# A change to a kernel

A Trainium2 kernel in Tile. Each change is traced through the code before it is run; then its result is given, and at the end why.

## The inputs

From the reference program:

~~~python
D_MODEL = 1024
BATCH = 1
SEQ = 1024
DEPTH = 1
HGRN_EXPAND = 128
HGRN_WIDTH = D_MODEL
HGRN_HEADS = HGRN_WIDTH // HGRN_EXPAND
HGRN_HEAD_V = HGRN_WIDTH // HGRN_HEADS
HGRN_CHUNK = 16
POOL_WINDOWS = (2, 4, 8, 16)
POOL_GROUPS = len(POOL_WINDOWS)
POOL_WIDTH = D_MODEL
POOL_GROUP_DIM = POOL_WIDTH // POOL_GROUPS
D_FF = 4 * D_MODEL
IN_COLS = 4 * HGRN_WIDTH + POOL_WIDTH + 2 * D_MODEL
DEEPNORM_ALPHA = (2.0 * DEPTH) ** 0.25
DEEPNORM_BETA = (8.0 * DEPTH) ** -0.25
LN_EPS = 1e-5
RMS_EPS = 1e-6
kernel_name = "hgrn2_multiscale_pool_gated_hybrid_deepnorm"
_drawn_inputs = setup_inputs
def setup_inputs(seed: int = 0) -> dict:
    key = jax.random.key(seed)
    ks = jax.random.split(key, 15)
    f32 = jnp.float32
    nrm = lambda k, s: jax.random.normal(k, s, f32)
    return {
        "x": nrm(ks[0], (BATCH, SEQ, D_MODEL)),
        "w_in": nrm(ks[1], (DEPTH, D_MODEL, IN_COLS)) * D_MODEL ** -0.5,
        "lb_logits": nrm(ks[2], (DEPTH + 1, HGRN_WIDTH)) * 0.5,
        "hgrn_norm_g": 1.0 + 0.05 * nrm(ks[3], (DEPTH, HGRN_WIDTH)),
        "w_a": nrm(ks[4], (DEPTH, HGRN_WIDTH, D_MODEL)) * HGRN_WIDTH ** -0.5,
        "w_pool": nrm(ks[5], (DEPTH, POOL_GROUPS, POOL_GROUP_DIM, POOL_GROUP_DIM)) * POOL_GROUP_DIM ** -0.5,
        "pool_scale": 1.0 + 0.05 * nrm(ks[6], (DEPTH, POOL_WIDTH)),
        "w_out": nrm(ks[7], (DEPTH, D_MODEL, D_MODEL)) * (D_MODEL ** -0.5) * DEEPNORM_BETA,
        "ln1_g": 1.0 + 0.05 * nrm(ks[8], (DEPTH, D_MODEL)),
        "ln1_b": 0.02 * nrm(ks[9], (DEPTH, D_MODEL)),
        "w_up": nrm(ks[10], (DEPTH, D_MODEL, D_FF)) * D_MODEL ** -0.5,
        "w_down": nrm(ks[11], (DEPTH, D_FF, D_MODEL)) * (D_FF ** -0.5) * DEEPNORM_BETA,
        "ln2_g": 1.0 + 0.05 * nrm(ks[12], (DEPTH, D_MODEL)),
        "ln2_b": 0.02 * nrm(ks[13], (DEPTH, D_MODEL)),
    }
def setup_inputs(seed=0):
    import zlib
    import numpy as np
    out = dict(_drawn_inputs(seed))
    spreads = {}
    factors = {'lb_logits': 6.24, 'hgrn_norm_g': 8.0, 'pool_scale': 4.593, 'ln1_b': 2.727, 'ln2_b': 2.755}
    for name, (base, spread) in spreads.items():
        noise = np.random.default_rng([zlib.crc32(name.encode()), seed]).standard_normal(out[name].shape)
        drawn = base * np.exp(spread * noise) if base else spread * noise
        out[name] = __import__('jax').numpy.asarray(drawn.astype(out[name].dtype))
    for name, factor in factors.items():
        out[name] = (out[name] * factor).astype(out[name].dtype)
    return out
~~~

## The kernel

This version passes the check below. Parts that the changes do not touch are left out, as marked.

~~~python
import math
from contextlib import ExitStack, nullcontext
import concourse.bass as bass
import concourse.tile as tile
from concourse import mybir
from concourse.masks import make_identity
from concourse._compat import with_exitstack
F32 = mybir.dt.float32
F32R = mybir.dt.float32r
U32 = mybir.dt.uint32
AF = mybir.ActivationFunctionType
ALU = mybir.AluOpType
_TC = dict(schedule_with_timeline_sim=True)
P = 128
S = 1024
D = 1024
FF = 4096
KT = D // P
HEADS = 8
HALF = 512
CH = HALF // P
SUB = 16
# ... lines 23 to 28 stand in the diff
RMS_EPS = 1e-6
QSCALE = float(P) ** -0.5
PSUM = bass.MemoryType.PSUM
# ... lines 32 to 50 left out
):
    nc = tc.nc
    V, A, G, PE = nc.vector, nc.scalar, nc.gpsimd, nc.tensor
    x2, out2 = x[0], out[0]
    w_in, w_a, w_out, w_up, w_down, w_pool = (
        t[0] for t in (w_in, w_a, w_out, w_up, w_down, w_pool)
    )
    const = ctx.enter_context(tc.tile_pool(name="const", bufs=1))
    pp = ctx.enter_context(tc.tile_pool(name="pp", bufs=4, space=PSUM))
    hd = ctx.enter_context(tc.tile_pool(name="hd", bufs=1, space=bass.MemoryType.DRAM))
    stat = ctx.enter_context(tc.tile_pool(name="stat", bufs=1))
# ... lines 62 to 70 stand in the diff
        return f"{s}_{seq[0]}"
    def act_tile():
        return act.tile([P, 2, HALF], F32R, tag="act", name=nm("act"))
    def ps_tile(tag="pj", bufs=4):
# ... lines 75 to 95 stand in the diff
            PE.matmul(ps, wh, xh, start=i == 0, stop=False)
            PE.matmul(ps, wh, xl, start=False, stop=False)
            PE.matmul(ps, wl, xh, start=False, stop=i == n - 1)
    def split_act(src):
        t = act_tile()
        hi, lo = t[:, 0], t[:, 1]
# ... lines 102 to 107 stand in the diff
    G.memset(cmask, 1.0)
    G.affine_select(
        out=cmask, in_=cmask, compare_op=ALU.is_ge, fill=0.0, base=0,
        pattern=[[1, P]], channel_multiplier=-1,
    )
    eps_rms = const.tile([P, 1], F32, name="eps_rms")
    G.memset(eps_rms, RMS_EPS)
    eps_ln = const.tile([P, 1], F32, name="eps_ln")
    G.memset(eps_ln, LN_EPS)
# ... lines 117 to 153 stand in the diff
    e01 = const.tile([P, 16], F32, name="e01")
    V.tensor_max(lb, prm[:, 0:8], prm[:, 8:16])
    V.tensor_sub(e01[:, 0:8], prm[:, 0:8], lb)
    V.tensor_sub(e01[:, 8:16], prm[:, 8:16], lb)
    A.activation(e01, e01, AF.Exp)
    V.tensor_add(lb, e01[:, 0:8], e01[:, 8:16])
# ... lines 160 to 246 stand in the diff
            T2 = T.rearrange("p (b e) -> p b e", e=2)
            p32 = small("p32", [P, CH, 4])
            p32f = p32.rearrange("p c b -> p (c b)")
            G.tensor_mul(p32f, T2[:, :, 0], T2[:, :, 1])
# ... lines 251 to 263 left out
            G.tensor_copy(ek[:, :, 1], p64[:, :, 1])
            G.tensor_mul(ek[:, :, 0], p64[:, :, 1], p32[:, :, 1])
            V.tensor_mul(q, q, fd)
            kc = tt("tD")
# ... lines 268 to 292 stand in the diff
                PE.transpose(pt[:, c * P : (c + 1) * P], ke[:, c * P : (c + 1) * P], ident)
            ket = tt("tH")
# ... lines 295 to 301 stand in the diff
                if state is None and c == 0:
                    V.tensor_copy(o, ds[:, 0:P])
                else:
                    prev = state[:, 3 * P :] if c == 0 else st[:, (c - 1) * P : c * P]
                    V.scalar_tensor_tensor(o, prev, dec[:, c : c + 1], ds[:, c * P : (c + 1) * P], ALU.mult, ALU.add)
            sc = ps_tile("hg", 2)
# ... lines 308 to 317 left out
            for c in range(CH):
                for b in (0, 2):
                    lo = c * P + b * 32
                    PE.matmul(
# ... lines 322 to 328 stand in the diff
            )
            o = ps_tile("hg", 2)
# ... lines 331 to 337 stand in the diff
            ss = small("ss", [P, CH])
            on = tt("tH")
            for c in range(CH):
                w = slice(c * P, (c + 1) * P)
# ... lines 342 to 344 left out
            for c in range(CH):
                w = slice(c * P, (c + 1) * P)
                A.activation(on[:, w], o[:, w], AF.Copy, scale=ss[:, c : c + 1])
            pt = ps_tile("tr", 2)
# ... lines 349 to 453 stand in the diff
        mv = stat.tile([P, 4], F32, tag="lmv", name=nm("lmv"), bufs=4)
        mean, rstd = mv[:, 0:1], mv[:, 2:3]
        V.bn_aggr(mv[:, 0:2], st)
        A.activation(rstd, mv[:, 1:2], AF.Sqrt, bias=eps_ln)
        if fast:
            parts = [slice(i, i + D // fast) for i in range(0, D, D // fast)]
# ... lines 460 to 466 left out
        V.tensor_scalar(mv[:, 3:4], mean, rstd, -1.0, ALU.mult, ALU.mult)
        A.activation(t, t, AF.Identity, bias=mv[:, 3:4], scale=rstd)
        V.tensor_mul(t, t, gamma)
# ... lines 470 to 541 stand in the diff
                r[t] = rows.tile([P, D], F32, tag="rows", name=nm("r"))
                st1[t] = stat_tile()
                nc.sync.dma_start(out=r[t], in_=x2[t * P : (t + 1) * P, :])
            ps = ps_tile()
# ... lines 546 to 557 left out
        for cc in range(2):
            for t in range(CH):
                mix(t, cc)
        first_tokens()
        for t in range(CH, 8):
            for cc in range(2):
# ... lines 564 to 583 stand in the diff
    def down_rows(b, out):
        rows_of = w_down[b * M * 2 * P : (b + 1) * M * 2 * P, :].rearrange("(n s p) c -> s p n c", s=2, p=P)
        def load(s, n, behind):
# ... lines 587 to 589 left out
    with tc.tile_pool(name="up", bufs=1, side="right", reuse_waits="tile") as up:
        n_c = [0]
        def c_tile():
# ... lines 593 to 599 stand in the diff
                w_load[:] = [nc.sync.dma_start(
                    out=t.rearrange("p k n c -> p k (n c)"),
                    in_=w_up[kh * HALF : (kh + 1) * HALF, i * 2 * P : (i + 1) * 2 * P].rearrange("(k p) c -> p k c", p=P),
                )]
                raw += [t[:, :, 0], t[:, :, 1]]
            return raw
        def w_part(src):
            return split(src, lambda: up.tile([P, CH, P], F32R, tag="w", name=nm("w"), bufs=12))
        def w_diff(a, b):
            t = up.tile([P, CH, P], F32, tag="t", name=nm("t"), bufs=3)
            V.tensor_sub(t, a, b)
            return t
        def copied(ps):
            t = c_tile()
            A.copy(t, ps)
            return t
        def added(a, ps):
            V.tensor_add(a, a, ps)
            return a
        def relu2(t, src):
            A.activation(t, src, AF.Relu)
# ... lines 621 to 649 stand in the diff
                nc.sync.dma_start(out=hid[i][slot], in_=t)
            s1 = c_tile()
            V.tensor_add(s1, h21, h22)
# ... lines 653 to 657 left out
            s2 = c_tile()
            V.tensor_sub(s2, s1, h11)
            put(2, s2)
            s4 = c_tile()
# ... lines 662 to 669 left out
        t1, t2 = f(act_tile()), [f(act_tile()) for _ in range(2)]
# ... lines 671 to 693 left out
        banks = [[ps_tile() for _ in range(CH)], [ps_tile(tag, 2) for tag in ("hg", "hg", "tr", "tr")]]
        ws = ws0
        def step(b, name, slot, chain, fresh):
            ops = []
            for g in range(2):
# ... lines 699 to 701 left out
                b11, b12, b21, b22 = quarters(ws, g)
# ... lines 703 to 710 left out
                src = dict(p1=b11, p2=b21, p7=t2[g], p6=t2[g], p4=t2[g], p5=t1, p3=b22)[name]
                ops.append((*parts(hh, hl, h), *parts(wh, wl, src)))
            for c in range(CH):
                ps = banks[1 - chain][c]
                w = slice(c * P, (c + 1) * P)
                for n in range(M):
                    hh, hl, wh, wl = (t[:, n % 2] for t in ops[n // 2])
                    PE.matmul(ps, hh[:, w], wh, start=fresh and n == 0, stop=False, skip_group_check=True)
                    PE.matmul(ps, hh[:, w], wl, start=False, stop=False, skip_group_check=True)
                    PE.matmul(ps, hl[:, w], wh, start=False, stop=n == M - 1, skip_group_check=True)
                yield c, ps
# ... lines 722 to 728 stand in the diff
        done = list(step(0, name, slot, chain, fresh))
        load_y(0)
        for c, ps in done:
            add_to(c, nh, ps)
    def last_norm(t):
# ... lines 734 to 744 left out
        parts = [slice(i, i + D // n) for i in range(0, D, D // n)]
# ... lines 746 to 752 left out
    dr = ctx.enter_context(tc.tile_pool(name="dr", bufs=1, side="right", reuse_waits="tile"))
    hf.append(dr.tile([P, 2, HALF], F32, tag="hf", name=nm("hf")))
    load_y(1)
    for b in range(NBLK):
        if b:
            ws = ws_nxt
        last = b == NBLK - 1
        for i, (name, slot, chain, fresh, (u, nh)) in enumerate(steps):
            if b == 0 and i == 0:
                continue
            if i == 2 and not last:
                ws_nxt = [(fw if b % 2 else dr).tile([P, M, D], F32, tag="draw", name=nm("draw"), bufs=2) for _ in range(2)]
                draws = down_rows(b + 1, ws_nxt)
# ... lines 766 to 772 stand in the diff
                if last and t == CH - 1 and name in ("p3", "p2"):
                    if name == "p3":
# ... lines 775 to 783 left out
def kernel(**inputs):
# ... lines 785 to 791 left out
    for name in _INS:
        a = _np.ascontiguousarray(inputs[name])
        arrays[f"in_{name}_dram"] = a
        args.append(nc.dram_tensor(f"in_{name}_dram", a.shape, _mybir.dt.from_np(a.dtype), kind="ExternalInput").ap())
    for i, (shape, dtype) in enumerate(_OUTS):
        dt = _mybir.dt.from_np(_np.dtype(dtype))
        args.append(nc.dram_tensor(f"out_{i}_dram", shape, dt, kind="ExternalOutput").ap())
# ... lines 799 to 803 left out
~~~

## The check

Each version is built for the chip and then run in the instruction-level simulator with its race detector on. The run must end, and the outputs must be finite and agree with the reference within bounds. A version can fail by a data race, a semaphore race, a deadlock, NaN or inf, wrong values, a read of memory that it has not written, or a refusal by the build. The simulator fills memory that was never written with NaN and refuses most reads of bytes that still belong to an earlier tile. Tile gives a tile its slot at its first write; tiles of one tag take their slots in the order in which the code first writes them, while other ready work may be reordered; a deadlock over slots is found when the kernel is built. The race detector takes semaphore waits and drains, with what follows from them, as order. Queue order serves between TensorE's matmuls and transposes, except in the row-tile case below; on another engine it does not order a compute instruction's write after an earlier compute instruction's read, whatever the distance. It also counts as data races, when nothing orders them, two engines on one PSUM bank and 32-partition quadrant, reads included; two matmuls from different row tiles of one tiling mode into one bank and quadrant; and two Pool instructions in which different Q7 cores both read or both write the same 16 partitions, the cores being counted from each operand's start partition. A wait on an engine's compute instruction covers its earlier compute instructions. Most reads of SBUF or PSUM bytes last written under another tensor's name are refused, padding included.

## Change 1, to the kernel above

~~~diff
--- before.py
+++ after.py
@@ -23,6 +23,8 @@
 NB = HALF // SUB
 HALO = 16
 LINE = 16
+NW = 12
+PRIO = 60
 WINDOWS = (2, 4, 8, 16)
 ALPHA = 2.0 ** 0.25
 LN_EPS = 1e-5
@@ -62,9 +64,7 @@
     pad = ctx.enter_context(tc.tile_pool(name="pad", bufs=1, side="right"))
     G.memset(pad.tile([P, 24], F32, name="pad_top"), 0.0)
     rows_scope, w_scope = ExitStack(), ExitStack()
-    act = ctx.enter_context(tc.tile_pool(name="act", bufs=21))
-    rows = rows_scope.enter_context(tc.tile_pool(name="rows", bufs=8, side="right"))
-    wp = w_scope.enter_context(tc.tile_pool(name="wp", bufs=3, side="right"))
+    act = ctx.enter_context(tc.tile_pool(name="act", bufs=28))
     seq = [0]
     def nm(s):
         seq[0] += 1
@@ -75,21 +75,6 @@
         return pp.tile([P, HALF], F32, tag=tag, name=nm("ps_" + tag), bufs=bufs)
     def f(t):
         return t.bitcast(F32)
-    def load_weight(src, shape, pool=None, tag="", bufs=3, urgent=True, tile_tag=None):
-        n = shape[0] * shape[1]
-        pool = pool or wp
-        with tc.high_priority() if urgent else nullcontext():
-            raw = wp.tile([P, 1024], F32, tag="raw", name=nm("raw"), bufs=2)
-            hi = pool.tile([P, 1024], F32R, tag=tile_tag or tag + "wh", name=nm("wh"), bufs=None if tile_tag else bufs)
-            lo = pool.tile([P, 1024], F32R, tag=tile_tag or tag + "wl", name=nm("wl"), bufs=None if tile_tag else bufs)
-            nc.sync.dma_start(out=raw[:, :n].rearrange("p (a b) -> p a b", b=shape[1]), in_=src)
-            A.copy(hi[:, :n], raw[:, :n])
-            V.tensor_sub(lo[:, :n], raw[:, :n], f(hi[:, :n]))
-        return tuple(t[:, :n].rearrange("p (a b) -> p a b", b=shape[1]) for t in (hi, lo))
-    def load_cols(src, c0, kt=KT, ncols=P, **kw):
-        return load_weight(src[:, c0 : c0 + ncols].rearrange("(k p) c -> p k c", p=P), (kt, ncols), **kw)
-    def load_rows(src, r0, **kw):
-        return load_weight(src[r0 : r0 + P, :].rearrange("p (k c) -> p k c", c=HALF), (2, HALF), **kw)
     def mm3(ps, terms):
         n = len(terms)
         for i, (wh, wl, xh, xl) in enumerate(terms):
@@ -102,6 +87,14 @@
         A.copy(hi, src)
         V.tensor_sub(lo, src, f(hi))
         return hi, lo
+    def split(src, tile_of):
+        hi, lo = tile_of(), tile_of()
+        A.copy(hi, src)
+        V.tensor_sub(lo, src, f(hi))
+        return hi, lo
+    def split_into(t, src):
+        A.copy(t[:, 0], src)
+        V.tensor_sub(t[:, 1], src, f(t[:, 0]))
     ident = const.tile([P, P], F32, name="ident")
     make_identity(nc, ident)
     cmask = const.tile([P, P], F32, name="cmask")
@@ -117,37 +110,120 @@
     inv_n = const.tile([P, HALO], F32, name="inv_n")
     for i in range(HALO):
         G.memset(inv_n[:, i : i + 1], 1.0 / (i + 1))
-    xh = [[None] * KT for _ in range(2)]
-    xl = [[None] * KT for _ in range(2)]
-    def split_x(u, rt, th, tl, step=CH, banks=False):
-        for k in range(KT):
-            t = act_tile()
-            th[u][k], tl[u][k] = t[:, 0], t[:, 1]
-        for c0 in range(0, CH, step):
-            w = slice(c0 * P, (c0 + step) * P)
-            for k in range(KT):
-                ps = ps_tile("hg" if k % 2 and banks else "tr", 2)
-                for c in range(c0, c0 + step):
-                    PE.transpose(ps[:, c * P : (c + 1) * P], rt[c][:, k * P : (k + 1) * P], ident)
-                A.copy(th[u][k][:, w], ps[:, w])
-                V.tensor_sub(tl[u][k][:, w], ps[:, w], f(th[u][k][:, w]))
-    rt = []
-    for t in range(8):
-        rt.append(rows.tile([P, D], F32, tag="rows", name=nm("xr")))
-        nc.sync.dma_start(out=rt[t], in_=x2[t * P : (t + 1) * P, :])
-        if t == 0:
-            early = {D: load_cols(w_in, D, urgent=False)}
-    split_x(0, rt[:CH], xh, xl, 2, True)
-    early[0] = load_cols(w_in, 0, urgent=False)
-    split_x(1, rt[CH:], xh, xl, CH, True)
-    prm_r = f(act_tile())[0:32, 0, 0:P]
-    nc.sync.dma_start(out=prm_r[0:16, :], in_=lb_logits.rearrange("l (j p) -> (l j) p", p=P))
-    nc.sync.dma_start(out=prm_r[16:24, :], in_=hgrn_norm_g[0].rearrange("(j p) -> j p", p=P))
-    nc.sync.dma_start(out=prm_r[24:32, :], in_=pool_scale[0].rearrange("(j p) -> j p", p=P))
-    prm = const.tile([P, 32], F32, name="prm")
-    ps = ps_tile("tr", 2)
-    PE.transpose(ps[:, 0:32], prm_r, ident[0:32, 0:32])
-    V.tensor_copy(prm, ps[:, 0:32])
+    r = [None] * 8
+    xp = {name: [None] * CH for name in ("a11", "a12", "a22", "s1", "s2", "s3", "s4")}
+    def transposed_parts(tiles, off, name, kp, tag):
+        ps = ps_tile(tag, 2)
+        for c in range(CH):
+            PE.transpose(ps[:, c * P : (c + 1) * P], tiles[c][:, off + kp * P : off + (kp + 1) * P], ident)
+        xp[name][kp] = act_tile()
+        split_into(xp[name][kp], ps)
+    def row_sums(t):
+        a11, a12 = r[t - CH][:, :HALF], r[t - CH][:, HALF:]
+        a21, a22 = r[t][:, :HALF], r[t][:, HALF:]
+        s1 = s1_rows[t - CH]
+        V.tensor_add(s1, a21, a22)
+        V.tensor_sub(a21, a11, a21)
+        V.tensor_sub(a11, s1, a11)
+        V.tensor_sub(a12, a12, a11)
+    def first_tokens(names=("a11", "a12")):
+        for name in names:
+            for kp in range(CH):
+                transposed_parts(r[:CH], HALF if name == "a12" else 0, name, kp, "tr")
+    def second_tokens(order):
+        where = dict(s2=(r[:CH], 0), s3=(r[CH:], 0), s1=(s1_rows, 0), a22=(r[CH:], HALF), s4=(r[:CH], HALF))
+        for i, name in enumerate(order):
+            tiles, off = where[name]
+            with tc.high_priority(None if i == 0 else -60 * i):
+                for kp in range(CH):
+                    transposed_parts(tiles, off, name, kp, "hg" if kp % 2 and i < 2 else "tr")
+    def prod(ps, w, name, first):
+        wh, wl = w
+        for k in range(CH):
+            th, tl = xp[name][k][:, 0], xp[name][k][:, 1]
+            PE.matmul(ps, wh[:, k], th, start=first and k == 0, stop=False, skip_group_check=True)
+            PE.matmul(ps, wh[:, k], tl, start=False, stop=False, skip_group_check=True)
+            PE.matmul(ps, wl[:, k], th, start=False, stop=k == CH - 1, skip_group_check=True)
+    def w_raw(src, c1, c2):
+        raw = []
+        for kh in range(2):
+            t = wq.tile([P, CH, 2, P], F32, tag="raw", name=nm("raw"), bufs=2)
+            rows_of = src[kh * HALF : (kh + 1) * HALF, :].rearrange("(k p) c -> p k c", p=P)
+            for n, c in enumerate((c1, c2)):
+                nc.sync.dma_start(out=t[:, :, n], in_=rows_of[:, :, c : c + P])
+            raw += [t[:, :, 0], t[:, :, 1]]
+        return raw
+    def w_tile():
+        return wq.tile([P, CH, P], F32R, tag="w", name=nm("w"), bufs=NW)
+    def w_part(src):
+        return split(src, w_tile)
+    def w_diff(a, b):
+        t = wq.tile([P, CH, P], F32, tag="t", name=nm("t"), bufs=2)
+        V.tensor_sub(t, a, b)
+        return t
+    def c_tile():
+        return ca.tile([P, HALF], F32, tag="c", name=nm("c"))
+    def pair(src, c1, c2, rooms, takes, pz_tag="pj"):
+        b11, b12, b21, b22 = w_raw(src, c1, c2)
+        pa, pc, pz = ps_tile(), ps_tile(), ps_tile(pz_tag, 4 if pz_tag == "pj" else 2)
+        def copied(room, ps):
+            c = room()
+            A.copy(c, ps)
+            return c
+        def added(c, ps):
+            V.tensor_add(c, c, ps)
+            return c
+        prod(pa, w_part(b11), "a11", True)
+        c11 = copied(rooms[0], pa)
+        prod(pc, w_part(b21), "a12", True)
+        t2 = w_diff(b22, b12)
+        prod(pz, w_part(t2), "s3", True)
+        with tc.high_priority(PRIO):
+            takes[0](added(c11, pc))
+            c22 = copied(rooms[2], pz)
+        V.tensor_add(t2, t2, b11)
+        prod(pa, w_part(t2), "s2", False)
+        with tc.high_priority(PRIO):
+            c21 = copied(rooms[1], pa)
+        V.tensor_sub(t2, b21, t2)
+        t1 = w_diff(b12, b11)
+        prod(pa, w_part(t1), "s1", False)
+        prod(pz, w_part(t2), "a22", False)
+        with tc.high_priority(PRIO):
+            takes[3](added(c22, pa))
+        prod(pa, w_part(b22), "s4", False)
+        with tc.high_priority(PRIO):
+            takes[2](added(c21, pz))
+            takes[1](pa)
+    one = const.tile([P, 1], F32, name="one")
+    G.memset(one, 1.0)
+    ca = ctx.enter_context(tc.tile_pool(name="ca", bufs=4, reuse_waits="tile"))
+    s1_rows = [c_tile() for _ in range(CH)]
+    wq = w_scope.enter_context(tc.tile_pool(name="wq", bufs=1, side="right", reuse_waits="tile"))
+    with tc.tile_pool(name="xr", bufs=8, side="right", reuse_waits="tile") as xr:
+        for t in range(8):
+            r[t] = xr.tile([P, D], F32, tag="xr", name=nm("xr"))
+        def load_x(t, i):
+            w = slice(i * HALF, (i + 1) * HALF)
+            nc.sync.dma_start(out=r[t][:, w], in_=x2[t * P : (t + 1) * P, w])
+        for i in range(2):
+            for t in range(CH):
+                load_x(t, i)
+        for t in range(CH, 8):
+            for i in range(2):
+                load_x(t, i)
+        first_tokens()
+        for t in range(CH, 8):
+            row_sums(t)
+        second_tokens(("s3", "s2", "s1", "a22", "s4"))
+        prm_r = xr.tile([32, P], F32, tag="prm", name="prm_r", bufs=1)
+        nc.scalar.dma_start(out=prm_r[0:16, :], in_=lb_logits.rearrange("l (j p) -> (l j) p", p=P))
+        nc.scalar.dma_start(out=prm_r[16:24, :], in_=hgrn_norm_g[0].rearrange("(j p) -> j p", p=P))
+        nc.scalar.dma_start(out=prm_r[24:32, :], in_=pool_scale[0].rearrange("(j p) -> j p", p=P))
+        prm = const.tile([P, 32], F32, name="prm")
+        ps = ps_tile("tr", 2)
+        PE.transpose(ps[:, 0:32], prm_r, ident[0:32, 0:32])
+        V.tensor_copy(prm, ps[:, 0:32])
     g_col, pscale = prm[:, 16:24], prm[:, 24:32]
     lb = const.tile([P, 8], F32, name="lb")
     one_lb = const.tile([P, 8], F32, name="one_lb")
@@ -160,87 +236,131 @@
     V.reciprocal(lb, lb)
     V.tensor_mul(lb, lb, e01[:, 0:8])
     V.tensor_scalar(one_lb, lb, -1.0, 1.0, ALU.mult, ALU.add)
-    with tc.tile_pool(name="tmp", bufs=1, side="right") as tmp:
+    def dram(name, width=HALF):
+        return hd.tile([P, width], F32, tag=name, name=name)
+    od = [[dram(f"o{h}_{u}") for u in range(2)] for h in range(HEADS)]
+    gad = [[dram(f"ga{j}_{u}") for u in range(2)] for j in range(8)]
+    gbd = [[dram(f"gb{j}_{u}") for u in range(2)] for j in range(8)]
+    pvd = [dram(f"pv{j}", S) for j in range(8)]
+    pod = [[dram(f"po{j}_{u}") for u in range(2)] for j in range(8)]
+    with tc.tile_pool(name="tmp", bufs=1, side="right", reuse_waits="tile") as tmp:
         starts = tmp.tile([P, NB, SUB], F32, name="starts")
         G.memset(starts, 0.0)
         G.memset(starts[:, :, 0:1], 1.0)
-        att = [tmp.tile([P, CH, P], F32, name=f"att{i}") for i in range(2)]
+        att = [tmp.tile([P, CH, P], F32, name=f"att{i}") for i in range(1)]
         for t in att:
             G.memset(t, 0.0)
         def tt(tag, bufs=1):
             return tmp.tile([P, HALF], F32, tag=tag, name=nm(tag), bufs=bufs)
         def tw(tag, bufs=1):
-            width = HALF + (HALO if tag == "sig" else 2 * HALO)
-            return tmp.tile([P, width], F32, tag=tag, name=nm(tag), bufs=bufs)[:, : HALO + HALF]
+            return tmp.tile([P, HALF + 2 * HALO], F32, tag=tag, name=nm(tag), bufs=bufs)[:, : HALO + HALF]
         def small(tag, shape, bufs=2):
             n = math.prod(shape[1:])
             t = tmp.tile([P, max(n, LINE)], F32, tag=tag, name=nm(tag), bufs=bufs)[:, :n]
             return t if len(shape) == 2 else t.rearrange("p (a b) -> p a b", b=shape[2])
-        def project(c0, evac):
-            wh, wl = early[c0] if c0 in early else load_cols(w_in, c0)
-            for u in range(2):
-                ps = ps_tile()
-                n = HALF // 2 if c0 == D and u == 0 else HALF
-                for w in (slice(i, i + n) for i in range(0, HALF, n)):
-                    mm3(ps[:, w], [(wh[:, k], wl[:, k], xh[u][k][:, w], xl[u][k][:, w]) for k in range(KT)])
-                with tc.high_priority():
-                    evac(u, ps)
         def head_inputs(h):
-            fs, qs, og = [], [], []
-            def ev_f(u, ps):
-                t = tw("sig", 4)[:, :HALF]
-                A.activation(t, ps, AF.Sigmoid)
-                V.tensor_scalar(t, t, one_lb[:, h : h + 1], lb[:, h : h + 1], ALU.mult, ALU.add)
-                fs.append(t)
-            def ev_q(u, ps):
-                t = tt("q", 3)
-                A.activation(t, ps, AF.Sigmoid)
-                V.scalar_tensor_tensor(t, ps, QSCALE, t, ALU.mult, ALU.mult)
-                qs.append(t)
-            def ev_og(u, ps):
-                t = tt("og", 3)
-                A.activation(t, ps, AF.Sigmoid)
-                og.append(t)
-            project(1 * D + h * P, ev_f)
-            project(0 * D + h * P, ev_q)
-            project(3 * D + h * P, ev_og)
-            return fs, qs, og
-        def pair_values(h):
-            ws = [
-                load_weight(
-                    w_in[k4 * P : (k4 + 4) * P, 2 * D + h * P : 2 * D + (h + 2) * P].rearrange("(k p) c -> p k c", p=P),
-                    (4, 2 * P),
-                )
-                for k4 in (0, 4)
-            ]
-            vs = []
-            for u in range(2):
-                v = tmp.tile([P, CH, 2, P], F32, tag="v", name=nm("v"), bufs=3)
-                vs.append(v)
-                for c2 in range(0, CH, 2):
-                    ps = ps_tile()
-                    for c in range(2):
-                        w = slice((c2 + c) * P, (c2 + c + 1) * P)
-                        mm3(ps[:, c * 2 * P : (c + 1) * 2 * P], [
-                            (xh[u][k][:, w], xl[u][k][:, w], *(wt[:, k % 4] for wt in ws[k // 4])) for k in range(KT)
-                        ])
-                    with tc.high_priority():
-                        A.copy(v[:, c2 : c2 + 2].rearrange("p c h d -> p (c h d)"), ps)
-            return vs
+            fs, qs, og, vs = ([None, None] for _ in range(4))
+            def take_f(u):
+                def take(t):
+                    fs[u] = t
+                    A.activation(t, t, AF.Sigmoid)
+                    A.activation(t, t, AF.Identity, bias=lb[:, h : h + 1], scale=one_lb[:, h : h + 1])
+                return take
+            def take_q(u):
+                def take(src):
+                    t = qs[u] = tt("q", 3)
+                    A.activation(t, src, AF.Sigmoid)
+                    V.scalar_tensor_tensor(t, src, QSCALE, t, ALU.mult, ALU.mult)
+                return take
+            def take_og(u):
+                def take(t):
+                    og[u] = t
+                    A.activation(t, t, AF.Sigmoid)
+                return take
+            def take_v(u):
+                def take(src):
+                    if u == 0:
+                        t = c_tile()
+                        A.copy(t, src)
+                        src = t
+                    ps = ps_tile("tr", 2)
+                    for c in range(CH):
+                        PE.transpose(ps[:, c * P : (c + 1) * P], src[:, c * P : (c + 1) * P], ident)
+                    vs[u] = tmp.tile([P, CH, P], F32, tag="v", name=nm("v"), bufs=3)
+                    A.copy(vs[u].rearrange("p c d -> p (c d)"), ps)
+                return take
+            first = h == 0
+            pair(
+                w_in, D + h * P, h * P, (lambda: tt("f", 3), lambda: tt("f", 3), c_tile),
+                (take_f(0), take_q(0), take_f(1), take_q(1)), "hg" if first else "pj",
+            )
+            pair(
+                w_in, 3 * D + h * P, 2 * D + h * P, (lambda: tt("og", 3), lambda: tt("og", 3), c_tile),
+                (take_og(0), take_v(0), take_og(1), take_v(1)), "hg" if first else "pj",
+            )
+            return fs, qs, og, vs
+        def gates(j):
+            def take(dst, src=None):
+                def put(t):
+                    s = c_tile() if src else t
+                    A.activation(s, t, AF.Sigmoid)
+                    nc.sync.dma_start(out=dst, in_=s)
+                return put
+            pair(
+                w_in, 5 * D + j * P, 6 * D + j * P, (c_tile,) * 3,
+                (take(gad[j][0]), take(gbd[j][0], True), take(gad[j][1]), take(gbd[j][1])),
+            )
+        def pool_values(g):
+            def take(j, u, src=None):
+                def put(t):
+                    if src:
+                        s = c_tile()
+                        A.copy(s, t)
+                        t = s
+                    nc.sync.dma_start(out=pvd[j][:, u * HALF : (u + 1) * HALF], in_=t)
+                return put
+            j = 2 * g
+            pair(
+                w_in, 4 * D + j * P, 4 * D + (j + 1) * P, (c_tile,) * 3,
+                (take(j, 0), take(j + 1, 0, True), take(j, 1), take(j + 1, 1)),
+            )
+        def pool(j, u):
+            g = j // 2
+            win = WINDOWS[g]
+            pv = tw("pv")
+            if u == 0:
+                G.memset(pv[:, 0:HALO], 0.0)
+                nc.sync.dma_start(out=pv[:, HALO:], in_=pvd[j][:, :HALF])
+            else:
+                nc.sync.dma_start(out=pv, in_=pvd[j][:, HALF - HALO :])
+            cur = pv
+            for lev in range(g + 1):
+                s = 1 << lev
+                nx = tw("tA" if lev % 2 == 0 else "tC")
+                lo = 2 * s - 1
+                V.tensor_add(nx[:, lo:], cur[:, lo:], cur[:, lo - s : HALO + HALF - s])
+                cur = nx
+            n = HALO
+            if u == 0:
+                n += win - 1
+                V.tensor_mul(cur[:, HALO:n], cur[:, HALO:n], inv_n[:, : win - 1])
+                V.tensor_sub(pv[:, HALO:n], cur[:, HALO:n], pv[:, HALO:n])
+            V.scalar_tensor_tensor(pv[:, n:], cur[:, n:], 1.0 / win, pv[:, n:], ALU.mult, ALU.subtract)
+            nc.sync.dma_start(out=pod[j][u], in_=pv[:, HALO:])
         def blk(t):
             return t.rearrange("p (b s) -> p b s", s=SUB)
-        def pair(t):
+        def pairs_of(t):
             return t.rearrange("p (b e s) -> p b e s", e=2, s=SUB)
         def half64(t, e):
             return t.rearrange("p (c e b s) -> p c e b s", e=2, b=2, s=2 * SUB)[:, :, e]
         def bc(a, shape):
             return a.unsqueeze(len(a.shape)).to_broadcast(shape)
         def hgrn(h, u, ft, q, v, og, state):
-            fd = tt("tA")
+            fd = tw("tA")[:, :HALF]
             V.tensor_tensor_scan(fd, starts.rearrange("p b s -> p (b s)"), ft, 1.0, ALU.max, ALU.mult)
-            V.tensor_scalar(ft, ft, -1.0, 1.0, ALU.mult, ALU.add)
             k = ft
-            r = tt("tC")
+            A.activation(k, ft, AF.Identity, bias=one, scale=-1.0)
+            r = tw("tC")[:, :HALF]
             V.reciprocal(r, fd)
             T = small("T", [P, NB])
             G.tensor_copy(T, blk(fd)[:, :, SUB - 1])
@@ -268,25 +388,25 @@
             V.tensor_mul(kc, k, r)
             kr = tt("tE")
             V.tensor_mul(blk(kr), blk(kc), bc(T, [P, NB, SUB]))
-            V.tensor_copy(pair(kc)[:, :, 0], pair(kr)[:, :, 0])
+            A.copy(pairs_of(kc)[:, :, 0], pairs_of(kr)[:, :, 0])
             qc = tt("tF")
-            V.tensor_copy(pair(qc)[:, :, 1], pair(q)[:, :, 1])
+            A.copy(pairs_of(qc)[:, :, 1], pairs_of(q)[:, :, 1])
             V.tensor_mul(
-                pair(qc)[:, :, 0], pair(q)[:, :, 0],
-                bc(pair(r)[:, :, 0, SUB - 1], [P, NB // 2, SUB]),
+                pairs_of(qc)[:, :, 0], pairs_of(q)[:, :, 0],
+                bc(pairs_of(r)[:, :, 0, SUB - 1], [P, NB // 2, SUB]),
             )
-            V.tensor_mul(pair(q)[:, :, 1], pair(q)[:, :, 1], bc(T2[:, :, 0], [P, NB // 2, SUB]))
-            V.tensor_mul(pair(kr)[:, :, 0], pair(kr)[:, :, 0], bc(T2[:, :, 1], [P, NB // 2, SUB]))
+            V.tensor_mul(pairs_of(q)[:, :, 1], pairs_of(q)[:, :, 1], bc(T2[:, :, 0], [P, NB // 2, SUB]))
+            V.tensor_mul(pairs_of(kr)[:, :, 0], pairs_of(kr)[:, :, 0], bc(T2[:, :, 1], [P, NB // 2, SUB]))
             q64 = tmp.tile([P, CH, 2, 32], F32, tag="q64", name=nm("q64"))
             k64 = tmp.tile([P, CH, 2, 32], F32, tag="k64", name=nm("k64"))
-            V.tensor_copy(q64[:, :, 0], half64(q, 1)[:, :, 0])
+            A.copy(q64[:, :, 0], half64(q, 1)[:, :, 0])
             V.tensor_mul(q64[:, :, 1], half64(q, 1)[:, :, 1], bc(p32[:, :, 2], [P, CH, 32]))
-            V.tensor_copy(k64[:, :, 1], half64(kr, 0)[:, :, 1])
+            A.copy(k64[:, :, 1], half64(kr, 0)[:, :, 1])
             V.tensor_mul(k64[:, :, 0], half64(kr, 0)[:, :, 0], bc(p32[:, :, 1], [P, CH, 32]))
-            qi = tt("tA")
+            qi = tw("tA")[:, :HALF]
             b32 = lambda t: t.rearrange("p (b s) -> p b s", s=32)
             V.tensor_mul(b32(qi), b32(q), bc(eq.rearrange("p c b -> p (c b)"), [P, 16, 32]))
-            ke = tt("tC")
+            ke = tw("tC")[:, :HALF]
             V.tensor_mul(b32(ke), b32(kr), bc(ek.rearrange("p c b -> p (c b)"), [P, 16, 32]))
             pt = ps_tile("tr", 2)
             for c in range(CH):
@@ -295,7 +415,7 @@
             A.copy(ket, pt)
             ds = ps_tile("hg", 2)
             for c in range(CH):
-                PE.matmul(ds[:, c * P : (c + 1) * P], ket[:, c * P : (c + 1) * P], v[:, c, h % 2], start=True, stop=True)
+                PE.matmul(ds[:, c * P : (c + 1) * P], ket[:, c * P : (c + 1) * P], v[:, c], start=True, stop=True)
             st = tt("st", 2)
             for c in range(CH):
                 o = st[:, c * P : (c + 1) * P]
@@ -322,7 +442,7 @@
                         sc[b * 32 : b * 32 + 32, lo + 32 : lo + 64],
                         kr[:, lo : lo + 32], q[:, lo + 32 : lo + 64], start=True, stop=True,
                     )
-            at = att[(2 * h + u) % 2]
+            at = att[(2 * h + u) % 1]
             V.copy_predicated(
                 at, cmask.bitcast(U32).unsqueeze(1).to_broadcast([P, CH, P]),
                 sc.rearrange("p (c t) -> p c t", t=P),
@@ -331,7 +451,7 @@
             for c in range(CH):
                 w = slice(c * P, (c + 1) * P)
                 first = state is None and c == 0
-                PE.matmul(o[:, w], at[:, c], v[:, c, h % 2], start=True, stop=first)
+                PE.matmul(o[:, w], at[:, c], v[:, c], start=True, stop=first)
                 if not first:
                     prev = state[:, 3 * P :] if c == 0 else st[:, (c - 1) * P : c * P]
                     PE.matmul(o[:, w], qi[:, w], prev, start=False, stop=True)
@@ -349,105 +469,69 @@
             for c in range(CH):
                 PE.transpose(pt[:, c * P : (c + 1) * P], on[:, c * P : (c + 1) * P], ident)
             V.scalar_tensor_tensor(og, pt, g_col[:, h : h + 1], og, ALU.mult, ALU.mult)
-            return st, split_act(og)
-        m = [None] * 8
-        def apply_w_a(hp, parts):
-            ws = [load_rows(w_a, (hp + i) * P) for i in range(2)]
-            for j in range(8):
-                if m[j] is None:
-                    m[j] = rows.tile([P, S], F32, tag="rows", name=nm("m"))
+            nc.sync.dma_start(out=od[h][u], in_=og)
+            return st
+        nxt = head_inputs(0)
+        for h in range(HEADS):
+            fs, qs, og, vs = nxt
+            state = None
             for u in range(2):
-                for j in range(8):
-                    ps = ps_tile()
-                    mm3(ps, [
-                        (*(w[:, j // CH, j % CH * P : (j % CH + 1) * P] for w in ws[i]), *parts[hp + i][u])
-                        for i in range(2)
-                    ])
-                    mu = m[j][:, u * HALF : (u + 1) * HALF]
-                    if hp == 0:
-                        A.copy(mu, ps)
-                    else:
-                        V.tensor_add(mu, mu, ps)
-        nxt = head_inputs(0)
-        vs_nxt = pair_values(0)
-        parts = {}
-        for h in range(HEADS):
-            fs, qs, og = nxt
-            if h % 2 == 0:
-                vs = vs_nxt
-            state, parts[h] = None, []
-            for u in range(2):
-                state, hl = hgrn(h, u, fs[u], qs[u], vs[u], og[u], state)
-                parts[h].append(hl)
+                state = hgrn(h, u, fs[u], qs[u], vs[u], og[u], state)
             if h + 1 < HEADS:
                 nxt = head_inputs(h + 1)
-                if h % 2:
-                    vs_nxt = pair_values(h + 1)
-            if h >= 2 and h % 2 == 0:
-                apply_w_a(h - 2, parts)
-        def pool_inputs(g):
-            pv = [[None, None], [None, None]]
-            for i in range(2):
-                def ev_pv(u, ps):
-                    t = tw("sig", 4)
-                    if u == 0:
-                        G.memset(t[:, 0:HALO], 0.0)
-                    else:
-                        G.tensor_copy(t[:, 0:HALO], pv[i][0][:, HALF:])
-                    A.copy(t[:, HALO:], ps)
-                    pv[i][u] = t
-                project(4 * D + (2 * g + i) * P, ev_pv)
-            return pv
-        pv = pool_inputs(0)
-        apply_w_a(6, parts)
-        merged = [[None] * KT for _ in range(2)]
-        for g, win in enumerate(WINDOWS):
-            if g:
-                pv = pool_inputs(g)
-            pl = [[None, None], [None, None]]
-            for u in range(2):
+            gates(h)
+            if h % 2 == 0:
+                pool_values(h // 2)
+            else:
+                for j in (h - 1, h):
+                    for u in range(2):
+                        pool(j, u)
+    merged = [[None] * KT for _ in range(2)]
+    with tc.tile_pool(name="mg", bufs=1, side="right", reuse_waits="tile") as mg:
+        def loaded(src, tag, bufs):
+            t = c_tile() if tag == "ld" else mg.tile([P, HALF], F32, tag=tag, name=nm(tag), bufs=bufs)
+            nc.sync.dma_start(out=t, in_=src)
+            return t
+        wps = []
+        for g in range(4):
+            raw = mg.tile([P, 2, 2 * P], F32, tag="praw", name=nm("praw"), bufs=1)
+            nc.sync.dma_start(out=raw, in_=w_pool[g].rearrange("(k p) c -> p k c", p=P))
+            wps.append(split(raw, lambda: mg.tile([P, 2, 2 * P], F32R, tag="wps", name=nm("wps"), bufs=8)))
+        for u in range(2):
+            gs = []
+            for g in range(4):
+                pl = []
                 for i in range(2):
-                    cur = pv[i][u]
-                    for lev in range(g + 1):
-                        s = 1 << lev
-                        nx = tw("tA" if lev % 2 == 0 else "tC")
-                        lo = 2 * s - 1
-                        V.tensor_add(nx[:, lo:], cur[:, lo:], cur[:, lo - s : HALO + HALF - s])
-                        cur = nx
-                    pd = tt("tD")
-                    V.scalar_tensor_tensor(pd, cur[:, HALO:], 1.0 / win, pv[i][u][:, HALO:], ALU.mult, ALU.subtract)
-                    if u == 0:
-                        V.tensor_mul(pd[:, : win - 1], cur[:, HALO : HALO + win - 1], inv_n[:, : win - 1])
-                        V.tensor_sub(pd[:, : win - 1], pd[:, : win - 1], pv[i][u][:, HALO : HALO + win - 1])
-                    hl = tmp.tile([P, 2, HALF], F32R, tag="v", name=nm("pl"), bufs=3)
-                    hi, lo = hl[:, 0], hl[:, 1]
-                    A.copy(hi, pd)
-                    V.tensor_sub(lo, pd, f(hi))
-                    pl[u][i] = (hi, lo)
-            wph, wpl = load_cols(w_pool[g], 0, kt=2, ncols=256)
-            for i in range(2):
-                j = 2 * g + i
-                gb = [None, None]
-                def ev_gb(u, ps):
-                    gb[u] = tt("og", 3)
-                    A.activation(gb[u], ps, AF.Sigmoid)
-                def ev_ga(u, ps):
-                    t = tt("tE")
-                    A.activation(t, ps, AF.Sigmoid)
-                    mu = m[j][:, u * HALF : (u + 1) * HALF]
-                    V.tensor_mul(mu, mu, t)
-                project(6 * D + j * P, ev_gb)
-                project(5 * D + j * P, ev_ga)
-                for u in range(2):
+                    t = act_tile()
+                    split_into(t, loaded(pod[2 * g + i][u], "ld", 4))
+                    pl.append((t[:, 0], t[:, 1]))
+                for i in range(2):
+                    j = 2 * g + i
                     ps = ps_tile()
-                    mm3(ps, [
-                        (wph[:, c, i * P : (i + 1) * P], wpl[:, c, i * P : (i + 1) * P], *pl[u][c])
-                        for c in range(2)
-                    ])
-                    V.scalar_tensor_tensor(gb[u], ps, pscale[:, j : j + 1], gb[u], ALU.mult, ALU.mult)
-                    mu = m[j][:, u * HALF : (u + 1) * HALF]
-                    V.tensor_add(mu, mu, gb[u])
-                    merged[u][j] = split_act(mu)
+                    wh, wl = wps[g]
+                    mm3(ps, [(wh[:, c, i * P : (i + 1) * P], wl[:, c, i * P : (i + 1) * P], *pl[c]) for c in range(2)])
+                    t = loaded(gbd[j][u], "gb", 10)
+                    V.scalar_tensor_tensor(t, ps, pscale[:, j : j + 1], t, ALU.mult, ALU.mult)
+                    gs.append(t)
+            banks = [ps_tile() for _ in range(CH)] + [ps_tile(tag, 2) for tag in ("hg", "hg", "tr", "tr")]
+            for k in range(KT):
+                raw = wq.tile([P, CH, 2, P], F32, tag="raw", name=nm("raw"), bufs=2).rearrange("p k n c -> p (k n c)")
+                nc.sync.dma_start(out=raw, in_=w_a[k * P : (k + 1) * P, :])
+                ws = [split(raw[:, i * HALF : (i + 1) * HALF].rearrange("p (k c) -> p k c", c=P), w_tile) for i in range(2)]
+                t = act_tile()
+                split_into(t, loaded(od[k][u], "ld", 4))
+                for j in range(KT):
+                    wh, wl = (w[:, j % CH] for w in ws[j // CH])
+                    for i, (a, b) in enumerate(((wh, t[:, 0]), (wh, t[:, 1]), (wl, t[:, 0]))):
+                        PE.matmul(
+                            banks[j], a, b, start=k == 0 and i == 0, stop=k == KT - 1 and i == 2, skip_group_check=True
+                        )
+            for j in range(KT):
+                t = loaded(gad[j][u], "ga", 4)
+                V.tensor_mul(t, t, banks[j])
+                V.tensor_add(t, t, gs[j])
+                merged[u][j] = split_act(t)
+    rows = rows_scope.enter_context(tc.tile_pool(name="rows", bufs=8, side="right", reuse_waits="tile"))
     def stats(t, cc, st):
         V.bn_stats(st[:, cc], t[:, cc * HALF : (cc + 1) * HALF])
     def layer_norm(t, st, gamma, beta, fast=0):
@@ -470,72 +554,39 @@
         G.tensor_add(t, t, beta)
     def stat_tile():
         return stat.tile([P, 2, 6], F32, tag="lst", name=nm("lst"), bufs=8)
-    def ln_params(pool, **srcs):
+    def ln_params(tile_of, *srcs):
         out = []
-        for name, src in srcs.items():
-            out.append(pool.tile([P, D], F32, tag="ln_" + name, name="ln_" + name))
+        for src in srcs:
+            out.append(tile_of())
             nc.scalar.dma_start(out=out[-1], in_=src.to_broadcast([P, D]))
         return out
     NP = FF // P // 2
     hid = [[hd.tile([P, HALF], F32, tag=f"h{i}_{s}", name=f"h{i}_{s}") for s in range(7)] for i in range(NP)]
     xd = [hd.tile([P, D], F32, tag=f"x{t}", name=f"x{t}") for t in range(8)]
-    r = [None] * 8
-    xp = {name: [None] * CH for name in ("a11", "a12", "a22", "s1", "s2", "s3", "s4")}
-    def split(src, tile_of):
-        hi, lo = tile_of(), tile_of()
-        A.copy(hi, src)
-        V.tensor_sub(lo, src, f(hi))
-        return hi, lo
-    def split_into(t, src):
-        A.copy(t[:, 0], src)
-        V.tensor_sub(t[:, 1], src, f(t[:, 0]))
-    def transposed_parts(tiles, off, name, kp, tag):
-        ps = ps_tile(tag, 2)
-        for c in range(CH):
-            PE.transpose(ps[:, c * P : (c + 1) * P], tiles[c][:, off + kp * P : off + (kp + 1) * P], ident)
-        xp[name][kp] = act_tile() if name in ("a11", "a12", "s2", "s1") else xx_tile()
-        split_into(xp[name][kp], ps)
-    def row_sums(t):
-        a11, a12 = r[t - CH][:, :HALF], r[t - CH][:, HALF:]
-        a21, a22 = r[t][:, :HALF], r[t][:, HALF:]
-        s1 = s1_rows[t - CH]
-        V.tensor_add(s1, a21, a22)
-        V.tensor_sub(a21, a11, a21)
-        V.tensor_sub(a11, s1, a11)
-        V.tensor_sub(a12, a12, a11)
-    def first_tokens():
-        for off, name in ((0, "a11"), (HALF, "a12")):
-            for kp in range(CH):
-                transposed_parts(r[:CH], off, name, kp, "tr")
-    def second_tokens():
-        for i, (tiles, off, name) in enumerate((
-            (r[:CH], 0, "s2"), (r[CH:], 0, "s3"), (s1_rows, 0, "s1"), (r[CH:], HALF, "a22"), (r[:CH], HALF, "s4"),
-        )):
-            with tc.high_priority(None if i == 0 else -60 * i):
-                for kp in range(CH):
-                    transposed_parts(tiles, off, name, kp, "hg" if kp % 2 and i < 2 else "tr")
-    def up_prod(ps, w, name, first):
-        wh, wl = w
-        for k in range(CH):
-            th, tl = xp[name][k][:, 0], xp[name][k][:, 1]
-            PE.matmul(ps, wh[:, k], th, start=first and k == 0, stop=False, skip_group_check=True)
-            PE.matmul(ps, wh[:, k], tl, start=False, stop=False, skip_group_check=True)
-            PE.matmul(ps, wl[:, k], th, start=False, stop=k == CH - 1, skip_group_check=True)
-    ca = ctx.enter_context(tc.tile_pool(name="ca", bufs=4, reuse_waits="tile"))
-    s1_rows = [ca.tile([P, HALF], F32, tag="c", name=nm("s1")) for _ in range(CH)]
+    s1_rows[:] = [c_tile() for _ in range(CH)]
     with tc.tile_pool(name="wo", bufs=1, side="right", reuse_waits="tile") as mp:
         st1 = [None] * 8
         wo = []
         for cc in range(2):
             for k2 in range(0, KT, 2):
-                hi, lo = load_weight(
-                    w_out[k2 * P : (k2 + 2) * P, cc * HALF : (cc + 1) * HALF].rearrange("(k p) c -> p k c", p=P),
-                    (2, HALF), **({} if len(wo) < 6 else dict(pool=mp, tag="m", bufs=5)),
+                raw = wq.tile([P, CH, 2, P], F32, tag="raw", name=nm("raw"), bufs=2).rearrange("p k n c -> p (k n c)")
+                raw = raw.rearrange("p (k c) -> p k c", c=HALF)
+                nc.sync.dma_start(
+                    out=raw,
+                    in_=w_out[k2 * P : (k2 + 2) * P, cc * HALF : (cc + 1) * HALF].rearrange("(k p) c -> p k c", p=P),
                 )
                 for k in range(2):
-                    wo.append((hi[:, k], lo[:, k]))
+                    n = len(wo)
+                    if n < NW // 2:
+                        hi, lo = (w_tile().rearrange("p k c -> p (k c)") for _ in range(2))
+                    else:
+                        t = act_tile() if n < 12 else mp.tile([P, 2, HALF], F32R, tag="wo", name=nm("wo"), bufs=4)
+                        hi, lo = t[:, 0], t[:, 1]
+                    A.copy(hi, raw[:, k])
+                    V.tensor_sub(lo, raw[:, k], f(hi))
+                    wo.append((hi, lo))
             if cc == 0:
-                g1, b1 = ln_params(mp, g1=ln1_g, b1=ln1_b)
+                g1, b1 = ln_params(lambda: f(act_tile()).rearrange("p a b -> p (a b)"), ln1_g, ln1_b)
         def mix(t, cc):
             u, c = divmod(t, CH)
             if cc == 0:
@@ -564,20 +615,16 @@
                 mix(t, cc)
         begun = []
         for i in range(2):
-            src = w_up[:, i * 2 * P : i * 2 * P + P].rearrange("(k p) c -> p k c", p=P)
-            hi, lo = load_weight(src, (KT, P), pool=act, tile_tag="act")
+            raw = wq.tile([P, CH, 2, P], F32, tag="raw", name=nm("raw"), bufs=2).rearrange("p k n c -> p (k n) c")
+            nc.sync.dma_start(out=raw, in_=w_up[:, i * 2 * P : i * 2 * P + P].rearrange("(k p) c -> p k c", p=P))
+            hi, lo = split(raw, lambda: act_tile().rearrange("p a (k c) -> p (a k) c", c=P))
             ps = ps_tile(), ps_tile()
             for j, name in enumerate(("a11", "a12")):
-                up_prod(ps[j], (hi[:, j * CH : (j + 1) * CH], lo[:, j * CH : (j + 1) * CH]), name, True)
+                prod(ps[j], (hi[:, j * CH : (j + 1) * CH], lo[:, j * CH : (j + 1) * CH]), name, True)
             begun.append(ps)
-    xx = ctx.enter_context(tc.tile_pool(name="xx", bufs=7, reuse_waits="tile"))
-    n_x = [0]
-    def xx_tile():
-        n_x[0] += 1
-        return act_tile() if 7 < n_x[0] <= 12 else xx.tile([P, 2, HALF], F32R, tag="x", name=nm("x"))
-    second_tokens()
+    second_tokens(("s2", "s3", "s1", "a22", "s4"))
+    rows_scope.close()
     w_scope.close()
-    rows_scope.close()
     fw = ctx.enter_context(tc.tile_pool(name="fw", bufs=1, side="right", reuse_waits="tile"))
     ws0 = [fw.tile([P, 4, D], F32, tag="draw", name=nm("draw"), bufs=2) for _ in range(2)]
     M = 4
@@ -593,7 +640,7 @@
             n_c[0] += 1
             return (up if n_c[0] % 2 else ca).tile([P, HALF], F32, tag="c", name=nm("c"), bufs=4)
         w_load = []
-        def w_raw(i):
+        def up_raw(i):
             raw = []
             for kh in range(2):
                 t = up.tile([P, CH, 2, P], F32, tag="raw", name=nm("raw"), bufs=2)
@@ -621,29 +668,29 @@
             A.activation(t, t, AF.Square)
             return t
         for i in range(NP):
-            b11, b12, b21, b22 = w_raw(i)
+            b11, b12, b21, b22 = up_raw(i)
             pa, pc = begun[i] if i < 2 else (ps_tile(), ps_tile())
             pz = ps_tile("hg", 2)
             if i >= 2:
-                up_prod(pa, w_part(b11), "a11", True)
+                prod(pa, w_part(b11), "a11", True)
             c11 = copied(pa)
             if i >= 2:
-                up_prod(pc, w_part(b21), "a12", True)
+                prod(pc, w_part(b21), "a12", True)
             if i == NP - 2:
                 for load in down_rows(0, ws0):
                     load(w_load[0])
             t1 = w_diff(b12, b11)
             t2 = w_diff(b22, t1)
-            up_prod(pa, w_part(t2), "s2", False)
+            prod(pa, w_part(t2), "s2", False)
             h11 = relu2(added(c11, pc), c11)
             c21 = copied(pa)
-            up_prod(pz, w_part(w_diff(b22, b12)), "s3", True)
+            prod(pz, w_part(w_diff(b22, b12)), "s3", True)
             c22 = copied(pz)
-            up_prod(pa, w_part(t1), "s1", False)
+            prod(pa, w_part(t1), "s1", False)
             V.tensor_sub(t2, b21, t2)
-            up_prod(pz, w_part(t2), "a22", False)
+            prod(pz, w_part(t2), "a22", False)
             h22 = relu2(added(c22, pa), c22)
-            up_prod(pa, w_part(b22), "s4", False)
+            prod(pa, w_part(b22), "s4", False)
             h21 = relu2(added(c21, pz), c21)
             h12 = relu2(c_tile(), pa)
             def put(slot, t):
@@ -722,7 +769,7 @@
         def load_y(u):
             for t in range(u * CH, u * CH + CH):
                 r[t] = (
-                    f(xx_tile()).rearrange("p a b -> p (a b)") if t < 7 else dr.tile([P, D], F32, tag="y7", name="y7")
+                    f(act_tile()).rearrange("p a b -> p (a b)") if t < 7 else dr.tile([P, D], F32, tag="y7", name="y7")
                 )
                 nc.gpsimd.dma_start(out=r[t], in_=xd[t])
         name, slot, chain, fresh, (u, nh) = steps[0]
@@ -766,7 +813,7 @@
             if i > 2 and not last and draws:
                 draws.pop(0)(h_load[0])
             if i == 2 and last:
-                g2, b2 = ln_params(dr, g2=ln2_g, b2=ln2_b)
+                g2, b2 = ln_params(lambda: dr.tile([P, D], F32, tag="ln", name=nm("ln"), bufs=2), ln2_g, ln2_b)
             for c, ps in step(b, name, slot, chain, fresh):
                 t = u * CH + c
                 add_to(t, nh, ps)
~~~

### Trace

1. The hunks, in order.
 - Constants NW=12, PRIO=60.
 - `act` goes 21 to 28 slots; `rows` and `wp` are no longer opened there; `load_weight`, `load_cols`, `load_rows` go.
 - `split`, `split_into` move up. The x prologue becomes `xr` (8 slots), `row_sums`, seven `xp` sets, `prod`, `w_raw`, `pair`, const `one`, and pools `ca`, `wq`.
 - `tmp` phase: DRAM tiles od/gad/gbd/pvd/pod, one `att`, tag `f`, `pool`; `pair(t)` becomes `pairs_of`; some copies move to ScalarE.
 - Value tile `v[:, c]`; og goes to DRAM.
 - New `mg` phase: pool matmul, w_a over 8 banks, merge.
 - `rows` opens late; wo sits in w/act/wo tiles; g1, b1 and the begun weights sit in act; `xx` goes; scope closes swap.
 - Up phase renames; `load_y` from act; ln tiles from `dr`.

2. Does `tmp` fit? Left side: act 28*4096=114688, ca 8192, const about 1440, stat about 640, together 124960. Right side: pad 96, wq 8192+24576+4096=36864. tmp: starts and att 4096; f, q, og, v 4*6144=24576; tA, tC, pv 3*2176=6528; tD, tE, tF, tH 8192; st 4096; q64 and k64 2048; small tiles about 1024; sum 50560. Total 212480 against about 208 KiB (the Trainium skill's SBUF page: 224 less 16 KiB). The hidden tiles are common to both versions, so the old total decides: left 86016+1408+640=88064; right 96+32768+32768+58880=124512; total 212576. The new one is 96 bytes smaller than one that built.

3. Other peaks. Rows phase: 124960+96+36864+32768+16384=211072. `mg`: 2048+16384+20480+8192=47104, below tmp. Final phase: fw 32768, dr 53248, together 211072. These fit.

4. Is the right-hand stack closed last-in first-out? wq opens, xr opens and closes, tmp likewise, mg likewise, then rows, then wo closes. `rows_scope.close()` then `w_scope.close()` matches the new opening order.

5. Are the seven operand sets right? `first_tokens` transposes a11, a12 before `row_sums` writes. For t=4: s1=a21+a22, a21 becomes a11-a21 (s3), a11 becomes s1-a11 (s2), a12 becomes a12-s2 (s4). The `where` table names r[CH:],0 for s3, r[:CH],0 for s2, r[:CH],HALF for s4. Every half of r is loaded by `load_x` first. 7*4=28 act tiles fill 28 slots.

6. `pair` algebra. w_raw yields kh0: b11, b12; kh1: b21, b22. pa = a11·b11, copied to c11, plus pc gives C11. t2=b22-b12 goes with s3 into pz; t2+b11 with s2 onto pa, copied to c21; t2=b21-t2 with a22 onto pz; t1=b12-b11 with s1 onto pa. c22+pa=C22, then s4·b22 gives C12 in pa, c21+pz=C21. These are the Winograd products of the up phase, in another order. Takes are indexed 0=C11, 1=C12, 2=C21, 3=C22; the tuple (f0, q0, f1, q1) agrees, token half u selecting the row and c1/c2 the column.

7. PSUM bits in `pair`: pa starts once at k=0 of a11, later prods have start False, and the bank holds only this group. pz starts with s3 and continues with a22. The mid-group read `copied(room, pa)` is a tracked read before the next write, which Tile makes wait; the Trainium skill's PSUM page allows a synchronised mid-group read. No bank is shared by two groups here.

8. Slot cycles. During h=0, s1_rows hold all four c slots; c22's first write waits for the s1 transposes, written earlier and needing r, act slots, which are free, and `tr` PSUM slots, which the earlier splits release. A gates pair needs c11, c22, c21 and s: four of four, c11 going free after its DMA. q and v write u=1 before u=0, but `head_inputs(h+1)` follows both hgrn calls of h in code, so three slots suffice with program order as a legal schedule.

9. Act slots around w_out: merged 16, wo n=6..11 6, g1/b1 2, so 24. `first_tokens` takes 8: four free, the rest from merged[0], whose readers, mix t=0..3, are written earlier. The count becomes 24-8+8=24, and the begun hi/lo add 4: 28. The second tokens want 20: merged[1] 8, wo 6, g1/b1 2, begun 4, exactly 20, all with earlier-written last reads. No later tile is needed to free any.

10. w tags in that phase: NW//2=6 pairs take 12 w slots; the begun weights use act, so no thirteenth is asked. mp covers n=12..15 with 4 slots.

11. y tiles: previously seven in xx, with act 21 serving the rest. Now 28 in one tag leave 21 after seven y tiles, the same count. y7 stays in dr. Some lines of that phase are left out; the counts shown are unchanged.

12. Pooling. For u=0, pv[0:16] is zeroed, pv[16:528] loaded; u=1 loads columns 496..1023, 528 wide, both halves written by `pool_values(h//2)` one head earlier. Level 3: lo=15, reads cur[7:520], and level 2 wrote from 7. Output reads start at 16. For u=0 window 16, n=31 and inv_n[:15] gives 1/1..1/15. Tags tA/tC alternate, so no level reads the tile it writes.

13. hgrn. `take_v` transposes [dims, tokens] into [tokens, d] per chunk, matching v[:, c]. f is lb+one_lb·sigmoid through bias and scale operands; `one` is memset. k overwrites ft after the scan's read. att with %1 gives index 0; the upper part stays zero from the memset, and the next predicated copy waits for the matmul reads. ScalarE copies are strided SBUF forms, which are legal.

14. mg phase. Banks: 4 pj, 2 hg, 2 tr = 8; the pool matmuls release pj first. For k=0 start only with i==0, last stop at k=7, i=2. w_a row k, column j through ws[j//4][:, j%4]. wps keeps 8 live in 8; gb 8 live in 10. Merge: ga·bank + gs, one PSUM input. Every DRAM tile (od for 8 heads, gad, gbd, pod for 8 j) has its writer before the reader, under the same name, and Tile tracks these.

15. Names: `c_tile`, `w_part`, `w_diff` are rebound only in the up phase, after the last `pair` call, and `up_raw` avoids shadowing. Whether an unseen hgrn line calls the old one-argument `pair` cannot be read; the printed uses are all renamed.

16. Pool engine: the new memsets start at partition 0 over 128 partitions, so each Q7 core keeps its own 16. DMAs touch only SBUF and DRAM.

17. Weighing: no fault was followed to a failure. The riskiest new access is the second-token fill of act at 28 of 28, closed by the earlier-written last reads of step 9; the next is the tmp space, closed by the comparison in step 2. The forecast is that the version passes, with residual risk in hidden lines and in tight slots.

Verdict before the run: it passes the check (chance of passing: 83 in 100).

### Result

The version passed the check.

## Why change 1 passed

A near version deadlocked:

~~~text
DeadlockException: Deadlock detected!
Tile raw_97_629 (needed by I-630, InstDMACopy from kernel.py::153) is waiting for a slot of tag 'raw' of pool 'wq' (bufs=2); all of that tag's slots are held by raw_70_482, raw_71_485.
Tile t_85_551 (needed by I-552, InstTensorTensor from kernel.py::162) is waiting for a slot of tag 't' of pool 'wq' (bufs=2); all of that tag's slots are held by t_80_525, t_81_527.
Tile eq_290_1601 (needed by I-1602, InstMemset from kernel.py::376) is waiting for a slot of tag 'eq' of pool 'tmp' (bufs=2); all of that tag's slots are held by eq_133_797, eq_157_903.
[cut]
~~~

From that version to this one:

~~~diff
--- before.py
+++ after.py
@@ -131,8 +131,8 @@
             for kp in range(CH):
                 transposed_parts(r[:CH], HALF if name == "a12" else 0, name, kp, "tr")
-    def second_tokens():
-        for i, (tiles, off, name) in enumerate((
-            (r[:CH], 0, "s2"), (r[CH:], 0, "s3"), (s1_rows, 0, "s1"), (r[CH:], HALF, "a22"), (r[:CH], HALF, "s4"),
-        )):
+    def second_tokens(order):
+        where = dict(s2=(r[:CH], 0), s3=(r[CH:], 0), s1=(s1_rows, 0), a22=(r[CH:], HALF), s4=(r[:CH], HALF))
+        for i, name in enumerate(order):
+            tiles, off = where[name]
             with tc.high_priority(None if i == 0 else -60 * i):
                 for kp in range(CH):
@@ -177,14 +177,15 @@
         c11 = copied(rooms[0], pa)
         prod(pc, w_part(b21), "a12", True)
-        t1 = w_diff(b12, b11)
-        t2 = w_diff(b22, t1)
+        t2 = w_diff(b22, b12)
+        prod(pz, w_part(t2), "s3", True)
+        with tc.high_priority(PRIO):
+            takes[0](added(c11, pc))
+            c22 = copied(rooms[2], pz)
+        V.tensor_add(t2, t2, b11)
         prod(pa, w_part(t2), "s2", False)
         with tc.high_priority(PRIO):
-            takes[0](added(c11, pc))
             c21 = copied(rooms[1], pa)
         V.tensor_sub(t2, b21, t2)
-        prod(pz, w_part(w_diff(b22, b12)), "s3", True)
-        with tc.high_priority(PRIO):
-            c22 = copied(rooms[2], pz)
+        t1 = w_diff(b12, b11)
         prod(pa, w_part(t1), "s1", False)
         prod(pz, w_part(t2), "a22", False)
@@ -215,5 +216,5 @@
         for t in range(CH, 8):
             row_sums(t)
-        second_tokens()
+        second_tokens(("s3", "s2", "s1", "a22", "s4"))
         prm_r = xr.tile([32, P], F32, tag="prm", name="prm_r", bufs=1)
         nc.scalar.dma_start(out=prm_r[0:16, :], in_=lb_logits.rearrange("l (j p) -> (l j) p", p=P))
@@ -622,5 +623,5 @@
                 prod(ps[j], (hi[:, j * CH : (j + 1) * CH], lo[:, j * CH : (j + 1) * CH]), name, True)
             begun.append(ps)
-    second_tokens()
+    second_tokens(("s2", "s3", "s1", "a22", "s4"))
     rows_scope.close()
     w_scope.close()
~~~

Tag `t` of pool `wq` has two slots, so `pair` may keep only two difference tiles alive at once.

The passing code stays inside that. `t2 = w_diff(b22, b12)` serves `s3`. `V.tensor_add(t2, t2, b11)` then makes the `s2` operand in the same tile, and `V.tensor_sub(t2, b21, t2)` makes the `a22` operand. Only `t1 = w_diff(b12, b11)` adds a second tile.

The near version made `t1` and `t2` first and asked for a third with `prod(pz, w_part(w_diff(b22, b12)), "s3", True)`. At that point `t1` still awaited its split for `s1`, and `t2` its split for `a22`. Those splits first write tiles of tag `w`. The stated rule is that tiles of one tag are first written in code order, so they stand behind the `s3` split, which needs the third `t`. That closes a cycle.

The message shows `t_85_551` waiting on `t_80_525` and `t_81_527`, most likely that third difference and the pair's `t2` and `t1`. The `raw` wait fits as well: `w_part(b22)` for `s4` comes last, and the third difference has still to read `b12`, which lies in the other `raw` tile. The `eq` wait is likely downstream. The token-order edits match the new product order and are not needed for this cycle; each edit alone was not run.

On a chip. No chip run of this version is shown, and a pass in the simulator leaves that open.

The trace in hindsight. The forecast was right. One detail is false: step 13 says that the upper part of `att` stays zero. `cmask` keeps the columns at or above the partition index, so the predicated copy writes the upper part with the diagonal, and the part below the diagonal keeps the zeros of the memset. The step's conclusion holds all the same. The pass rests most on step 6, which walks the in-place updates of `t2` but reads them only as algebra. It never counts tag `t`: two live tiles, two slots. Step 8 checks slot cycles for `c`, `q` and `v`, and step 10 counts `w` only around w_out, so the tightest cycle in `pair` was left unexamined, and step 17 names others as riskiest. The result settles the doubt of step 15 about an old one-argument call of `pair`, the left-out lines of step 11, and the space estimates of steps 2 and 3.

To carry over. When a product sequence is reordered over a small tag, count the tiles still awaiting their last read at each new first write, and check whether those last reads need tiles of another tag queued behind the waiting one.
